# Two-layer transformer: differential attention, squared-ReLU MLP, sigmoid-gated residual, normalised output

A Trainium2 kernel in Tile, and a series of changes to it. Each change is traced through the code, then its result is given.

Each of two layers runs attention over 512 tokens, then an MLP in four chunks of four `up` units followed by `down`, then a gated residual step. A product of `mm3` is built from three float32r matmuls: ScalarE rounds an operand into a high part, VectorE or GpSimd subtracts to get the low part, and TensorE accumulates high-high, high-low and low-high in PSUM. Eight of the sixteen `up` units and every `down` combine quarters of the operands so that seven products do the work of eight. Weights arrive by DMA in 2 `raw` slots and 3 `q` slots and are split into 4 `wh` and 4 `wl` slots; `u` has one slot, `uh` and `ul` four each. Tile derives the semaphores and slot waits from the accesses, and `order` adds scheduling edges on top of them.

## The inputs

The reference program's inputs, by name, type and shape:

~~~text
x: float32 [1, 512, 1024]
p: float32 [2, 1, 512, 256]
t5_table: float32 [32, 16]
w_in_even: float32 [1, 1024, 3072]
w_out_even: float32 [1, 1024, 1024]
lambda_q1: float32 [1, 64]
lambda_k1: float32 [1, 64]
lambda_q2: float32 [1, 64]
lambda_k2: float32 [1, 64]
subln_g: float32 [1, 128]
w_in_odd: float32 [1, 1024, 3072]
w_out_odd: float32 [1, 1024, 1024]
norm_mix_g: float32 [2, 1024]
norm_mlp_g: float32 [2, 1024]
w_mlp_up: float32 [2, 1024, 4096]
w_mlp_down: float32 [2, 4096, 1024]
norm_ple_g: float32 [2, 1024]
w_ple_gate: float32 [2, 1024, 1024]
w_ple_proj: float32 [2, 256, 1024]
final_norm_g: float32 [1024]
~~~

## The kernel

This version passes the check below. Parts that the changes do not touch are left out, as marked.

~~~python
import math
from contextlib import ExitStack
from itertools import chain
import numpy as np
import concourse.bass as bass
import concourse.tile as tile
from concourse import mybir
from concourse.masks import make_identity
from concourse._compat import with_exitstack
F32 = mybir.dt.float32
F32R = mybir.dt.float32r
I32 = mybir.dt.int32
AF = mybir.ActivationFunctionType
ALU = mybir.AluOpType
AX = mybir.AxisListType
P = 128
D = 1024
S = 512
KT = D // P
QT = S // P
HD = 64
FF = 4 * D
PLE = 256
DEPTH = 2
NORM_EPS = 1e-6
SUBLN_EPS = 1e-5
LAMBDA_INIT = 0.8 - 0.6 * math.exp(-0.3 * 0)
BIG = 1e30
UL = 640
LOAD = (3, 1)
SHIFT = 96
COMBINE = ((0,), (1,), (2, 3), ())
WARM = 10
PVLAG = 2
GROUPS = ((2, 3, 0, 1), (0, 1, 2, 3))
SEVEN = {(1, 0), (1, 1), (1, 2), (2, 0), (2, 1), (2, 2), (3, 0), (3, 1)}
def _bucket(dist):
    n = np.maximum(dist, 0)
    nf = np.maximum(n, 1).astype(np.float32)
    large = 16 + (np.log(nf / np.float32(16)) / np.float32(math.log(8.0)) * np.float32(16)).astype(np.int32)
    return np.where(n < 16, n, np.minimum(large, 31))
# ... lines 42 to 61 left out
):
    nc = tc.nc
    uid = [0]
    def nm(s):
        uid[0] += 1
        return f"{s}_{uid[0]}"
    cpool = ctx.enter_context(tc.tile_pool(name="cpool", bufs=1))
    dpool = ctx.enter_context(tc.tile_pool(name="dpool", bufs=1, space=bass.MemoryType.DRAM))
    wpool = ctx.enter_context(tc.tile_pool(name="wpool", bufs=2))
    apool = ctx.enter_context(tc.tile_pool(name="apool", bufs=8))
    spool = ctx.enter_context(tc.tile_pool(name="spool", bufs=8))
    psum = ctx.enter_context(tc.tile_pool(name="psum", bufs=2, space=bass.MemoryType.PSUM))
    def const(shape, name, dtype=F32):
        return cpool.tile(shape, dtype, tag=name, name=name)
    T_BUFS = {"rs0": 1, "rs1": 1, "e": 5, "tmp": 1, "tmp2": 3}
    mix = []
    def t2k(tag, pool=None, dtype=F32):
        return (pool or (mix[0] if tag in ("tmp", "tmp2") else spool)).tile([P, S], dtype, tag=tag, name=nm(tag), bufs=T_BUFS.get(tag, 2))
    def col(name="c"):
        return mix[1].tile([P, 6], F32, tag="col", name=nm(name), bufs=10)
    PS_BUFS = {"mm": 2, "sc": 2, "tp": 2, "pv": 2}
    def ps(tag):
        return psum.tile([P, S], F32, tag=tag, name=nm(tag), bufs=PS_BUFS[tag])
    wide = ["mm", "mm", "sc", "sc", "tp", "tp", "pv", "pv"]
    wide_i = [0]
    def ps_wide():
        t = ps(wide[wide_i[0] % 8])
        wide_i[0] += 1
        return t
    lo_eng = [nc.gpsimd]
    def wload(src):
        raw = wpool.tile([P, src.shape[-1]], F32, tag="raw", name=nm("raw"), bufs=2)
        load[:] = [nc.sync.dma_start(raw, src).ins]
        return raw
    load = []
    def wsplit(raw, i, nk, n, pool=None):
        bufs = 4
        hi = (pool or wpool).tile([P, nk, n], F32R, tag="wh", name=nm("wh"), bufs=bufs)
        lo = (pool or wpool).tile([P, nk, n], F32R, tag="wl", name=nm("wl"), bufs=bufs)
# ... lines 101 to 111 left out
    def block(src, nk, n):
        raw = wload(src)
        return [wsplit(raw, i, nk, n) for i in range(src.shape[-1] // (nk * n))]
    warm_end = []
    def mm3(acc, lh, ll, rh, rl, start, stop, again=False):
        mm = nc.tensor.matmul(acc, lh, rh, start=start, stop=False, skip_group_check=again)
        if warm_end:
            order(mm.ins, warm_end.pop())
        nc.tensor.matmul(acc, lh, rl, start=False, stop=False, skip_group_check=again)
        return mm.ins, nc.tensor.matmul(acc, ll, rh, start=False, stop=stop, skip_group_check=again).ins
    def lin(acc, wh, wl, ahl, k0, nk, start=True, stop=True):
        for k in range(nk):
            ah, al = ahl[k0 + k]
            mm3(acc, wh[:, k], wl[:, k], ah, al, start and k == 0, stop and k == nk - 1)
    def lin_units(accs, ws, ahl, k0, nk, outer):
        pairs = [(i, k) for k in range(nk) for i in range(len(accs))] if outer else \
            [(i, k) for i in range(len(accs)) for k in range(nk)]
        for i, k in pairs:
            ah, al = ahl[k0 + k]
            mm3(accs[i], ws[i][0][:, k], ws[i][1][:, k], ah, al, k == 0, k == nk - 1)
            yield 2.0
    def run(units):
        for _ in units:
            pass
    LEAD = 8.0
    def interleave(units, total, steps):
        spent, at = -LEAD, 0
        for cost in units:
            spent += cost
            while at < len(steps) and at * (total - LEAD) < spent * len(steps):
                steps[at]()
                at += 1
        for step in steps[at:]:
            step()
    last_split, last_lo = [], []
    def split_tile(src, scale=None, bufs=8, behind=()):
        hi = apool.tile([P, S], F32R, tag="hi", name=nm("hi"), bufs=bufs)
        lo = apool.tile([P, S], F32R, tag="lo", name=nm("lo"), bufs=bufs)
        if scale is None:
            a = nc.scalar.activation(hi, src, AF.Copy)
            b = nc.vector.tensor_tensor(lo, src, hi.bitcast(F32), op=ALU.subtract)
            for later, earlier in zip((a, b), behind):
                order(later.ins, earlier)
        else:
            last_split[:] = [nc.scalar.activation(hi, src, AF.Copy, scale=scale).ins]
            last_lo[:] = [nc.vector.scalar_tensor_tensor(lo, src, scale, hi.bitcast(F32), op0=ALU.mult, op1=ALU.subtract).ins]
        return hi, lo
# ... lines 159 to 168 left out
    nc.vector.memset(eps_s, SUBLN_EPS)
    def rsqrt(y, t, mean, eps, eps_t, scale=1.0, tables=None):
        ln = nc.scalar.activation(y, mean, AF.Ln, bias=eps_t, scale=scale)
        if tables is not None:
            order(ln.ins, tables)
        ex = nc.scalar.activation(y, y, AF.Exp, scale=-0.5)
        nc.vector.tensor_tensor(t, y, y, op=ALU.mult)
        nc.vector.scalar_tensor_tensor(t, mean, eps / scale, t, op0=ALU.add, op1=ALU.mult)
        root[:] = [ex.ins, nc.vector.scalar_tensor_tensor(y, t, 3.0 / scale, y, op0=ALU.subtract, op1=ALU.mult).ins]
    root = []
    def use_tables(after):
        ins = nc.scalar.preload_act_table_set("natural_log_exp_and_others").ins
        for a in after:
            order(ins, a)
        return ins
    def order(later, earlier):
        tc.add_manual_dep(
            later, earlier.name,
            mybir.DependencyInfo(mybir.DependencyClass.NoSync, mybir.DependencyReason.DATA),
            reason="activation tables")
    late_add, gate = [], []
    class Norm:
        def __init__(self, kind, layer):
            self.kind, self.layer, self.hl, self.acc, self.adds = kind, layer, {}, None, []
        def done(self, k, stats=True, dma=None, defer=None):
            self.hl[k] = split_tile(h[k], gcol(self.kind, self.layer, k))
            if stats:
                self.stats(k, dma=dma, defer=defer)
        def stats(self, k, after=(), dma=None, defer=None):
            sq = dma if dma is not None and self.acc is not None else t2k("e" if self.acc else f"rs{(self.kind + self.layer) % 2}")
            act = nc.scalar.activation(sq, h[k], AF.Square)
# ... lines 200 to 210 left out
            else:
                add = nc.vector.tensor_tensor(self.acc, self.acc, sq, op=ALU.add)
                self.adds.append(add.ins)
                for a in late_add:
                    order(add.ins, a)
        def finish(self, tables=None, tag="tp"):
            mp = ps(tag)
            hi, lo = t2k("e", dtype=F32R), t2k("e", dtype=F32R)
            nc.scalar.activation(hi, self.acc, AF.Copy)
            nc.vector.tensor_tensor(lo, self.acc, hi.bitcast(F32), op=ALU.subtract)
            nc.tensor.matmul(mp, ones_r, hi, start=True, stop=False)
            nc.tensor.matmul(mp, ones_r, lo, start=False, stop=True)
            rsqrt(self.acc, t2k("e"), mp, NORM_EPS, eps_n, tables=tables)
            return self.acc
        def parts(self):
            return [self.hl[k] for k in range(KT)]
    def newton(y, x, t):
        nc.vector.tensor_tensor(t, y, y, op=ALU.mult)
        nc.vector.scalar_tensor_tensor(t, t, -0.5, x, op0=ALU.mult, op1=ALU.mult)
        nc.vector.scalar_tensor_tensor(y, t, 1.5, y, op0=ALU.add, op1=ALU.mult)
    def rsqrt_cols(dst, x, t):
        nc.vector.tensor_scalar(dst.bitcast(I32), x.bitcast(I32), 1, None, op0=ALU.arith_shift_right)
        nc.vector.tensor_scalar(
            dst.bitcast(I32), dst.bitcast(I32), -1, 0x5F3759DF, op0=ALU.mult, op1=ALU.add)
        for _ in range(3):
            newton(dst, x, t)
    def tok_cols(rstd):
        rp = ps("tp")
        for t in range(QT):
            nc.tensor.transpose(rp[:, t * P:(t + 1) * P], rstd[:, t * P:(t + 1) * P], ident)
        rc = mix[1].tile([P, QT], F32, tag="rcol", name=nm("rcol"), bufs=2)
        nc.vector.tensor_scalar(rc, rp.rearrange("p (t c) -> p t c", c=P)[:, :, 0], -0.5, None, op0=ALU.mult)
        return rc
    hall = const([P, KT, S], "h")
    h = [hall[:, k] for k in range(KT)]
    def gcol(kind, layer, k):
        j = 16 * kind + 8 * layer + k
        return gcols[:, j:j + 1]
# ... lines 249 to 256 left out
    raw0 = wpool.tile([P, 2 * KT * P], F32, tag="raw", name=nm("raw"), bufs=2)
    raw0v = raw0.rearrange("p (i k c) -> p i k c", i=2, k=KT)
    src0 = w_in[0, 0].rearrange("p (i k c) -> p i k c", i=2, k=KT)
    blk0 = [tuple(wpool.tile([P, KT, P], F32R, tag=t, name=nm(t), bufs=4) for t in ("wh", "wl")) for _ in range(2)]
# ... lines 261 to 273 left out
    urow = dpool.tile([2, 16, UL], F32, tag="urow", name="urow")
    def prepare():
        a, b, c, d = (mix[0].tile([P, S], F32, tag="bias", name=nm("prep"), bufs=4) for _ in range(4))
# ... lines 277 to 299 left out
    pjd = dpool.tile([DEPTH, KT, P, S], F32, tag="pjd", name="pjd")
    def ple_units(layer):
        raw = wpool.tile([P, 2 * KT * P], F32, tag="raw", name=nm("raw"), bufs=2)
# ... lines 303 to 305 left out
        for c in range(2):
            wh, wl = wsplit(raw, c, 2, 512)
            for i in range(4):
# ... lines 309 to 316 left out
                t = mix[0].tile([P, S], F32, tag="bias", name=nm("pjt"), bufs=4) if i % 2 else t2k("tmp2")
# ... lines 318 to 322 left out
    KLB = 2
    kl_i = [0]
    def mixer(layer, norm, nxt):
        st = ExitStack()
        mpool = st.enter_context(tc.tile_pool(name=f"mpool{layer}", bufs=2))
        small = st.enter_context(tc.tile_pool(name=f"small{layer}", bufs=2))
        mix[:] = [mpool, small]
        klz = [[mpool.tile([P, S], F32R, tag=f"klz{s}{x}", name=nm("klz"), bufs=1) for x in range(KLB)]
# ... lines 331 to 334 left out
        NSLOT = 13
        pth = [mpool.tile([P, NSLOT, P], F32R, tag=f"pth{i}", name=nm("pth"), bufs=1) for i in range(2)]
        ptl = [mpool.tile([P, NSLOT, P], F32R, tag=f"ptl{i}", name=nm("ptl"), bufs=1) for i in range(2)]
# ... lines 338 to 340 left out
        keep = [] if layer else [small.tile([P, S + 8], F32, tag=f"keep{x}", name=nm("keep"), bufs=1) for x in range(2)]
        keep_i = [0]
        if keep:
            diag = mpool.tile([P, S], F32, tag="diag", name=nm("diag"), bufs=1)
# ... lines 345 to 350 left out
        def statistics():
            if not layer:
                for k in range(KT):
                    norm.stats(k, last_split)
            stat["rstd"] = norm.finish(use_tables(sig_tail) if layer else None)
        nblk = [0]
        def next_block():
            nblk[0] += 1
            return w_in[layer, nblk[0] - 1]
        first = []
        lead_in = ["sc", "sc", "mm", "mm", "pv", "tp"]
        oT = [mpool.tile([P, S], F32, tag=f"o{k}", name=nm("o"), bufs=1) for k in range(KT)]
        def project(g, cur):
# ... lines 364 to 366 left out
            v = mpool.tile([P, QT, 512], F32R, tag="v", name=nm("v"), bufs=2)
# ... lines 368 to 422 left out
            def evacuate(isq, i, acc, qk, qscale):
# ... lines 424 to 428 left out
                if isq:
                    qq = [mpool.tile([P, S], F32R, tag="qq", name=nm("qq"), bufs=5) for _ in ends]
# ... lines 431 to 437 left out
                khs = [mpool.tile([P, S], F32R, tag="kh", name=nm("kh"), bufs=5) for _ in ends]
                kl_i[0] += 1
                def copies(which):
                    for s in which:
                        a, b = ends[s]
                        nc.scalar.activation(khs[s][a], f[a], AF.Copy)
                        nc.scalar.activation(khs[s][b], f[a], AF.Copy)
                    for s in which:
                        a = ends[s][0]
                        nc.vector.tensor_tensor(kls[s][a], f[a], khs[s][a].bitcast(F32), op=ALU.subtract)
# ... lines 448 to 461 left out
        def scores(hd, i):
            q, kh, kl = hd
            n = max(256, P * (i + 1))
            sp = ps("sc")
            qs = slice(i * P, (i + 1) * P)
            nc.tensor.matmul(sp[:, 0:n], q[:, qs], kh[:, 0:n], start=True, stop=False)
            nc.tensor.matmul(sp[:, 0:n], q[:, qs], kl[:, 0:n], start=False, stop=True)
            return sp
        def load_bias(slot):
            bt = mpool.tile([P, S], F32, tag="bias", name=nm("bias"), bufs=4)
            src = bass.AP(tensor=urow.tensor, offset=urow.offset + (layer * 16 + slot) * UL + 1, ap=[[1, P], [1, S]])
            nc.sync.dma_start(bt, src)
            return bt
        def soft(hd, bt, i, mn, s):
            n = P * (i + 1)
            sp = scores(hd, i)
            e = t2k("e")
            nc.vector.tensor_tensor_reduce(
                e[:, 0:n], sp[:, 0:n], bt[:, 0:n][:, ::-1], op0=ALU.add, op1=ALU.min,
                scale=1.0, scalar=3e38, accum_out=mn)
            nc.scalar.activation(e[:, 0:n], e[:, 0:n], AF.Exp, scale=-1.0, bias=mn, accum_out=s)
            return e
        def transpose(e, i):
            tp = ps("tp")
            for j in range(i + 1):
                nc.tensor.transpose(tp[:, j * P:(j + 1) * P], e[:, j * P:(j + 1) * P], ident)
            return tp
        def transposed(tp, i, pt):
            n = P * (i + 1)
            src = tp[:, 0:n].rearrange("p (j c) -> p j c", c=P)
            dh = pth[pt][:, i:i + 3 * i + 1:3, :]
            dl = ptl[pt][:, i:i + 3 * i + 1:3, :]
            a = nc.scalar.activation(dh, src, AF.Copy)
            evicts[:] = [a.ins, nc.vector.tensor_tensor(dl, src, dh.bitcast(F32), op=ALU.subtract).ins]
# ... lines 496 to 507 left out
        def attend(g, kind, v, heads):
            LAG = 3
# ... lines 510 to 573 left out
            def subnorm(x):
                o = oT[2 * g + x]
                hi, rs, lo = squares.pop(x)
                mp = ps("pv")
                nc.tensor.matmul(mp, ones_r, hi, start=True, stop=False)
                nc.tensor.matmul(mp, ones_r, lo, start=False, stop=True)
                rsqrt(rs, t2k("tmp2"), mp, SUBLN_EPS, eps_s, scale=float(D // P))
                nc.vector.scalar_tensor_tensor(o, o, gsub, rs, op0=ALU.mult, op1=ALU.mult)
            def step(n):
                m = n - LAG
                evict = lambda: None
                if 0 <= m < QT * nh:
                    tp = transpose(ready.pop(m), m % QT)
                    evict = lambda: transposed(tp, m % QT, pts[m // QT])
                if n < QT * nh:
                    ready[n] = weights(n // QT, n % QT, evict)
                else:
                    evict()
                m = n - LAG - PVLAG
                if m >= 0 and m % QT == QT - 1 and m // QT < nh:
                    combine(m // QT)
                m -= 3
                if kind == "diff" and m >= 0 and m % QT == QT - 1 and m // QT < nh:
                    subnorm(m // QT)
            return [(lambda n=n: step(n)) for n in range(QT * nh + LAG + PVLAG + 3 * (kind == "diff"))]
        groups = GROUPS[layer]
        tiles = [2 * g + d for g in groups for d in range(2)]
        ohl = []
        def spread(units, every):
            for x, cost in enumerate(units):
                if x % every == 0 and len(ohl) < 6:
                    ohl.append(split_tile(oT[tiles[len(ohl)]]))
                yield cost
        def out_first(behind=()):
            for c in range(4):
                blk = block(w_outa[layer, c], 6, P)
                accs = [ps("mm") for _ in range(2)]
                for k, i in [(k, i) for k in range(6) for i in range(2)] if c == 0 else \
                        [(k, i) for i in range(2) for k in range(6)]:
                    if k == len(ohl):
                        ohl.append(split_tile(oT[tiles[k]], behind=behind if k else ()))
                    mm3(accs[i], blk[i][0][:, k], blk[i][1][:, k], *ohl[k], k == 0, k == 5)
                    yield 2.0
# ... lines 617 to 620 left out
        for n, g in enumerate(groups[1:]):
            steps = attend(*cur)
            cur = []
            if layer == 0 and n == 2:
                interleave(chain(ple_units(0), project(g, cur)), 132.0, steps)
            else:
# ... lines 627 to 632 left out
        for c, (wh, wl) in enumerate(block(w_outb[layer], 2, 512)):
            for i in range(4):
                acc = ps_wide()
                cs = slice(i * P, (i + 1) * P)
                lin(acc, wh[:, :, cs], wl[:, :, cs], ohl, 6, 2)
                nc.vector.tensor_tensor(h[4 * c + i], h[4 * c + i], acc, op=ALU.add)
                nxt.done(4 * c + i)
        st.close()
    HW = S // 2
    T1, B11, T3, B21, B22, T2, T4 = range(7)
    A22, A11, A21, A12 = range(4)
    part_d = dpool.tile([DEPTH, QT, P, D], F32, tag="part", name="part")
    def mlp(layer, fpool, norm, nxt):
        ahl = norm.parts()
        rstd, hidden, combos, nat, low, high = [], {}, [], [], [], []
        NCH = 4
        def quarter(dtype=F32):
            return fpool.tile([P, 2, S], dtype, tag="q", name=nm("q"), bufs=3)
        def differences(u):
            nc.vector.tensor_tensor(u[:, 0], u[:, 0], u[:, 1], op=ALU.subtract)
            nc.vector.tensor_tensor(u[:, 1], u[:, 3], u[:, 1], op=ALU.subtract)
            nc.vector.scalar_tensor_tensor(u[:, 3], u[:, 0], -1.0, u[:, 3], op0=ALU.mult, op1=ALU.subtract)
            nc.vector.scalar_tensor_tensor(u[:, 2], u[:, 3], -1.0, u[:, 2], op0=ALU.mult, op1=ALU.subtract)
        def combine_inputs(m):
            u = quarter().rearrange("p a c -> p (a c)").rearrange("p (a c) -> p a c", a=4)
            for j in range(2):
                k = 2 * m + j
                nc.scalar.activation(
                    u[:, 2 * j:2 * j + 2].rearrange("p a c -> p (a c)"), h[k], AF.Copy, scale=gcol(1, layer, k))
            differences(u)
            hi, lo = (fpool.tile([P, SHIFT * (not m and t == "th") + 4 * HW], F32R, tag=f"{t}{m}", name=nm(t), bufs=1)[:, -4 * HW:]
                      .rearrange("p (a c) -> p a c", a=4) for t in ("th", "tl"))
            nc.scalar.activation(hi, u, AF.Copy)
            nc.vector.tensor_tensor(lo, u, hi.bitcast(F32), op=ALU.subtract)
            (h0, l0), (h1, l1) = ahl[2 * m], ahl[2 * m + 1]
            left, right = slice(0, HW), slice(HW, S)
            combos.append({T1: (hi[:, 0], lo[:, 0]), T3: (hi[:, 1], lo[:, 1]), T4: (hi[:, 2], lo[:, 2]), T2: (hi[:, 3], lo[:, 3]),
                           B11: (h0[:, left], l0[:, left]), B21: (h1[:, left], l1[:, left]), B22: (h1[:, right], l1[:, right])})
        def split(src, pair=None):
            hi, lo = pair or [wpool.tile([P, 2, S], F32R, tag=t, name=nm(t), bufs=4) for t in ("wh", "wl")]
            high[:] = [nc.scalar.activation(hi, src, AF.Copy).ins]
            low[:] = [nc.vector.tensor_tensor(lo, src, hi.bitcast(F32), op=ALU.subtract).ins]
            return hi, lo
        def up_products(ch, c, u):
            rv = wload(w_up[layer, 4 * ch + c]).rearrange("p (s c) -> p s c", s=4)
            s13, s24, one = quarter(), quarter(), quarter(F32R)
            nc.vector.tensor_tensor(s13, rv[:, A22:A11 + 1], rv[:, A21:A21 + 1].to_broadcast([P, 2, S]), op=ALU.add)
            nc.vector.tensor_tensor(s24[:, 0], s13[:, 0], rv[:, A11], op=ALU.add)
            nc.vector.tensor_tensor(s24[:, 1], s24[:, 0], rv[:, A12], op=ALU.add)
            w41 = split(rv[:, A22:A11 + 1])
            w2 = split(rv[:, A12:A12 + 1], (one[:, 0:1], one[:, 1:2]))
            for a in last_snap:
                order(high[0], a)
            last_snap.clear()
            w24 = split(s24)
            for a in snapped:
                order(high[0], a)
            w13 = split(s13)
            run0, first, second = (ps_wide()[:, 0:HW] for _ in range(3))
            snaps = [t2k(f"rs{layer % 2}"), t2k("e")]
            def product(acc, w, x, t, start, stop):
                for k in range(4):
                    cols = slice(k * P, k * P + P)
                    mm3(acc, w[0][:, x, cols], w[1][:, x, cols], *combos[k][t], start and k == 0, stop and k == 3, again=not start)
            def snap(x, acc):
                t = snaps[x // 2][:, (x % 2) * HW:(x % 2) * HW + HW]
                snapped[:] = [nc.scalar.activation(t, acc, AF.Copy).ins]
                return t
            left, right = rstd[0][:, 0:HW], rstd[0][:, HW:S]
            product(run0, w41, 1, B11, True, True)
            s1 = snap(0, run0)
            product(first, w2, 0, B21, True, True)
            product(run0, w24, 0, T2, False, True)
            s2 = snap(1, run0)
            nc.vector.tensor_tensor(u[:, B11], first, s1, op=ALU.add)
            product(second, w13, 0, T1, True, True)
            r5 = snap(2, second)
            product(run0, w13, 1, T3, False, True)
            s3 = snap(3, run0)
            product(second, w24, 1, B22, False, True)
            nc.vector.tensor_tensor(u[:, B22], s3, r5, op=ALU.add)
            nc.vector.scalar_tensor_tensor(u[:, B22], u[:, B22], 0.0, right, op0=ALU.min, op1=ALU.mult)
            nc.vector.tensor_tensor(u[:, T3], second, s2, op=ALU.add)
            top, bottom = (u[:, x:x + 2].rearrange("p a c -> p (a c)") for x in (B11, B21))
            chain = [nc.vector.scalar_tensor_tensor(top, top, 0.0, rstd[0], op0=ALU.max, op1=ALU.mult).ins]
            chain.append(nc.scalar.activation(top, top, AF.Square, scale=0.5).ins)
            product(run0, w41, 0, T4, False, True)
            chain.append(nc.vector.scalar_tensor_tensor(u[:, B21], run0, 0.0, left, op0=ALU.min, op1=ALU.mult).ins)
            chain.append(nc.scalar.activation(bottom, bottom, AF.Square, scale=0.5).ins)
            return chain
        def up(ch, c):
            if (ch, c) not in SEVEN:
                blk = block(w_up[layer, 4 * ch + c], KT, P)
                accs = [ps_wide() for _ in range(2)]
                run(lin_units(accs, blk, ahl, 0, KT, ch == 0 and c == 0))
                if not rstd:
                    rstd.append(norm.finish(use_tables(sig_tail) if layer == 0 else None))
            uh, ul = (fpool.tile([P, 7, HW], F32R, tag=t, name=nm(t), bufs=4) for t in ("uh", "ul"))
            u = fpool.tile([P, 7, HW], F32, tag="u", name=nm("u"), bufs=1)
            if (ch, c) in SEVEN:
                chain = up_products(ch, c, u)
            else:
                chain = []
                for i, acc in enumerate(accs):
                    ui = u[:, B11 + 2 * i:B11 + 2 * i + 2].rearrange("p a c -> p (a c)")
                    chain.append(nc.vector.scalar_tensor_tensor(ui, acc, 0.0, rstd[0], op0=ALU.max, op1=ALU.mult).ins)
                    chain.append(nc.scalar.activation(ui, ui, AF.Square, scale=0.5).ins)
            nc.vector.tensor_tensor(
                u[:, T1:T3 + 1:2], u[:, B11:B22 + 1:3], u[:, T3:T3 + 1].to_broadcast([P, 2, HW]), op=ALU.subtract)
            nc.vector.scalar_tensor_tensor(
                u[:, T2], u[:, T1], -1.0, u[:, B22], op0=ALU.mult, op1=ALU.subtract)
            t4 = nc.vector.scalar_tensor_tensor(
                u[:, T4], u[:, T2], -1.0, u[:, B21], op0=ALU.mult, op1=ALU.subtract)
            for x in (slice(0, 3), slice(3, 7)) if (ch, c) == (0, 3) else (slice(0, 7),):
                nc.scalar.activation(uh[:, x], u[:, x], AF.Copy)
                part = nc.vector.tensor_tensor(ul[:, x], u[:, x], uh[:, x].bitcast(F32), op=ALU.subtract)
            hidden[ch, c] = (uh, ul, part.ins, chain[0], chain[3], t4.ins)
        def load_parts():
            for t in range(QT):
                x = fpool.tile([P, D], F32, tag=f"tl{t}", name=nm("nat"), bufs=1)
                order(nc.sync.dma_start(x, part_d[layer, t]).ins, load[0])
                nat.append(x)
        def add_state(t):
            for i in range(2):
                tp = ps_wide()
                for k in range(4):
                    nc.tensor.transpose(tp[:, k * P:k * P + P], h[4 * i + k][:, t * P:t * P + P], ident)
                x = nat[t][:, i * S:i * S + S]
                nc.vector.tensor_tensor(x, x, tp, op=ALU.add)
        def turn(i, t, banks):
            for k in range(4):
                x, y = (t, k) if layer < DEPTH - 1 else (k, t)
                nc.tensor.transpose(banks[x][:, y * P:y * P + P], nat[t][:, i * S + k * P:i * S + k * P + P], ident)
            if layer < DEPTH - 1:
                to = hall[:, 4 * i:4 * i + 4, t * P:t * P + P]
                nc.vector.tensor_tensor(to, to, banks[t].rearrange("p (k c) -> p k c", k=4), op=ALU.add)
        def turned(i, banks):
            for k in range(4):
                if layer < DEPTH - 1:
                    nxt.done(4 * i + k)
                else:
                    nxt.hl[4 * i + k] = split_tile(banks[k], gcol(2, layer, 4 * i + k))
        def squares(i, t):
            nc.scalar.activation(t2k("e"), nat[t][:, i * S:i * S + S], AF.Square, accum_out=ssq[0][:, i, t:t + 1])
        ssq, last_snap, snapped = [], [], []
        def down(ch):
            first, last = ch == 0, ch == NCH - 1
            src = w_down[layer, ch].rearrange("p (b s a c) -> p b s a c", b=2, s=4, a=2)
            raws = [wpool.tile([P, 2 * KT * P], F32, tag="raw", name=nm("raw"), bufs=2).rearrange("p (s a c) -> p s a c", s=2, a=2)
                    for _ in range(2)]
            wts = [{A22: raws[0][:, 0], A21: raws[0][:, 1], A11: raws[1][:, 0], A12: raws[1][:, 1]},
                   {a: quarter() for a in (A11, A22, A21)}]
            def fetch(b, a):
                load[:] = [nc.sync.dma_start(wts[b][a], src[:, b, a]).ins]
            for b in range(2):
                for a in (A22, A21, A11):
                    fetch(b, a)
            fetch(0, A12)
            parts, banks = {}, {}
            adding = {} if first else dict(accum_op=ALU.add)
            def take(b, a, key):
                parts[key, b] = split(wts[b][a])
            def put(b, a, c):
                return nc.vector.tensor_tensor(wts[b][a], wts[b][a], wts[b][c], op=ALU.add).ins
            def product(key, b, t, bank, tag=None, rows=False):
                start = bank not in banks
                if start:
                    banks[bank] = [ps(tag) if last else ps_wide() for _ in range(2)]
                wh, wl = parts[key, b]
                pairs = [(m, x) for x in range(2) for m in range(2)] if rows else [(m, x) for m in range(2) for x in range(2)]
                for m, x in pairs:
                    uh, ul = hidden[ch, 2 * b + m][:2]
                    tk = slice(x * P, x * P + P)
                    mm3(banks[bank][x], uh[:, t, tk], ul[:, t, tk], wh[:, m], wl[:, m], start and m == 0, b == 1 and m == 1,
                        again=key in "637")
            def collect(bank, i, js, sign, add=True):
                for x in range(2):
                    e = t2k("e")
                    nc.scalar.activation(e, banks[bank][x], AF.Copy, scale=sign)
                    for j in js:
                        to = nat[2 * j + x][:, i * S:i * S + S] if last else part_d[layer, 2 * j + x, :, i * S:i * S + S]
                        (nc.gpsimd if add else nc.sync).dma_start(to, e, **(dict(accum_op=ALU.add) if add else {}))
            def settle(bank, i, js, op=ALU.add):
                for j in js:
                    for x in range(2):
                        to = nat[2 * j + x][:, i * S:i * S + S]
                        nc.vector.tensor_tensor(to, to, banks[bank][x], op=op)
                        if layer == DEPTH - 1:
                            squares(i, 2 * j + x)
            after = hidden[ch, 3][2]
            take(0, A22, "4")
            take(0, A11, "1")
            put(0, A22, A21)
            take(0, A22, "5")
            if first:
                take(0, A12, "2")
            take(1, A11, "1")
            take(1, A22, "4")
            product("4", 0, T4, "4", "mm")
            product("1", 0, B11, "0", "tp")
            product("5", 0, T1, "2", "sc")
            if first:
                product("2", 0, B21, "1", "mm")
            s2a = put(0, A22, A11)
            if first:
                order(s2a, hidden[ch, 3][5])
            take(0, A22, "6")
            product("1", 1, B11, "0")
            collect("0", 0, (0,), 1.0, ch > 0)
            order(put(1, A22, A21), after)
            take(1, A22, "5")
            if first:
                after = low[0]
            product("4", 1, T4, "4")
            if last:
                settle("4", 1, (0,), ALU.subtract)
            s2b = put(1, A22, A11)
            if not first:
                take(0, A12, "2")
            take(1, A22, "6")
            product("6", 0, T2, "0")
            order(put(1, A21, A11), after if first else s2b)
            wts[1][A12] = quarter()
            fetch(1, A12)
            order(put(0, A21, A11), after)
            product("5", 1, T1, "2")
            if last:
                settle("2", 1, (1,), ALU.subtract)
            product("6", 1, T2, "0")
            if first or last:
                collect("0", 0, (1,), 1.0, last)
            else:
                held = fpool.tile([P, 7, HW], F32, tag="u", name=nm("held"), bufs=1)[:, 0:4].rearrange("p (x a) c -> p x (a c)", x=2)
                for x in range(2):
                    nc.scalar.activation(held[:, x], banks["0"][x], AF.Copy)
            take(0, A21, "7")
            if not first:
                product("2", 0, B21, "1", "mm")
            take(1, A21, "7")
            product("7", 0, T3, "0")
            take(1, A12, "2")
            product("7", 1, T3, "0")
            if last:
                settle("0", 1, (0, 1), ALU.subtract)
            else:
                u3 = [t2k("e") for _ in range(2)]
                for e, acc in zip(u3, banks["0"]):
                    last_snap[:] = [nc.scalar.activation(e, acc, AF.Copy).ins]
                for j, bank in ((1, "2"), (0, "4")):
                    for x in range(2):
                        e = t2k("e") if j else u3[x]
                        nc.vector.scalar_tensor_tensor(e, banks[bank][x], -1.0, u3[x], op0=ALU.mult, op1=ALU.subtract)
                        (nc.sync if first else nc.gpsimd).dma_start(part_d[layer, 2 * j + x, :, S:D], e, **adding)
            s4a = put(0, A22, A12)
            if not first:
                order(s4a, s2b)
            take(0, A22, "3")
            product("2", 1, B21, "1")
            if last:
                settle("1", 0, (0,))
                right = [ps(t) for t in ("pv", "pv", "tp", "tp")]
                for t in range(2):
                    turn(1, t, right)
            else:
                collect("1", 0, (0,), 1.0)
            put(1, A22, A12)
            take(1, A22, "3")
            product("3", 0, B22, "2")
            if last:
                for t in range(2, QT):
# ... lines 903 to 905 left out
                n = (4, 256) if layer < DEPTH - 1 else (2, S)
                gate.append(wsplit(raw, 0, *n))
                gate.append(wsplit(raw, 1, *n))
            product("3", 1, B22, "2", rows=last)
            if first:
                collect("2", 0, (1,), 1.0)
            elif not last:
                for x in range(2):
                    e = t2k("e")
                    nc.vector.tensor_tensor(e, held[:, x], banks["2"][x], op=ALU.add)
                    nc.gpsimd.dma_start(part_d[layer, 2 + x, :, 0:S], e, accum_op=ALU.add)
            if not last:
                return
            left = [ps(t) for t in (("mm", "mm", "pv", "pv") if layer < DEPTH - 1 else ("mm", "mm", "pv", "pv"))]
            for t in range(2):
                turn(0, t, left)
            def rest():
                settle("2", 0, (1,))
                for t in range(2, QT):
                    turn(0, t, left)
                turned(0, left)
            return rest
        for ch in range(NCH):
            for c in range(4):
                up(ch, c)
                if ch == 0:
                    for m in COMBINE[c]:
                        combine_inputs(m)
                if (ch, c) == LOAD:
                    load_parts()
                if layer == DEPTH - 1 and ch == NCH - 1 and c in (1, 2):
                    for t in range(2):
                        add_state(2 * c - 2 + t)
            if ch == NCH - 1:
                pj = []
                for x in range(4):
                    t = fpool.tile([P, 2, S], F32, tag=f"th{x}", name=nm("pj"), bufs=1)
                    for y in range(2):
                        pj.append(t[:, y])
                if layer == DEPTH - 1:
                    gb = fpool.tile([P, 7, HW], F32, tag="u", name=nm("gb"), bufs=1).rearrange("p a c -> p (a c)")[:, 0:D]
                    ssq.append(fpool.tile([P, 2, QT], F32, tag="ssqn", name=nm("ssqn"), bufs=1))
            rest = down(ch)
        for x, t in enumerate(pj):
            nc.sync.dma_start(t, pjd[layer, x])
# ... lines 951 to 953 left out
        nc.sync.dma_start(gb, bass.AP(tensor=final_norm_g.tensor, offset=final_norm_g.offset, ap=[[0, P], [1, D]]))
        return pj, rest, quarter, nat, gb, ssq[0]
    def ple_t(layer, norm, nxt, pj, rest, quarter):
        ahl = norm.hl
        accs = [[ps(t) for _ in range(2)] for t in ("tp", "sc")]
        def contract(c, half, blk):
            wh, wl = blk
            for i, acc in enumerate(accs[c]):
                for k in range(4):
                    ah, al = ahl[4 - 4 * half + k]
                    cols = slice(i * P, i * P + P)
                    mm3(acc, wh[:, k, cols], wl[:, k, cols], ah, al, half == 0 and k == 0, half == 1 and k == 3)
        def close(c, rstd):
            for i, acc in enumerate(accs[c]):
                k = 2 * c + i
                gt = quarter()[:, 0]
                nc.vector.tensor_tensor(gt, acc, rstd, op=ALU.mult)
                sg = nc.scalar.activation(gt, gt, AF.Sigmoid, scale=-0.5)
                sig_tail[:] = [sg.ins]
                nc.vector.tensor_tensor(gt, gt, pj[k], op=ALU.mult)
                nc.vector.tensor_tensor(h[k], h[k], gt, op=ALU.add)
                nxt.done(k)
# ... lines 976 to 985 left out
        for c in range(2, 4):
            accs.append([ps("pv" if c == 2 else "mm") for _ in range(2)])
            raw = wload(w_gate[layer, c])
            for half in range(2):
                contract(c, half, wsplit(raw, half, 4, 256))
            if c == 3:
                close(2, rstd)
                ahead.append(block(w_in[layer + 1, 0], KT, P))
                close(3, rstd)
    def ple_final(layer, fpool, norm, pj, rest, quarter, hk, gb, ssqn):
        ahl = norm.hl
        ssq = [fpool.tile([P, 3], F32, tag=f"ssq{t}", name=nm("ssq"), bufs=1) for t in range(QT)]
        scaled = []
        def finish(t, r, left, right):
            scaled[:] = [nc.scalar.activation(hk[t][:, 0:512], hk[t][:, 0:512], AF.Copy, scale=r).ins]
            nc.vector.scalar_tensor_tensor(
                hk[t][:, 512:1024], hk[t][:, 512:1024], r, gb[:, 512:1024], op0=ALU.mult, op1=ALU.mult)
            if right is None:
                left.dma_start(out[0, t * P:(t + 1) * P, :], hk[t])
            else:
                left.dma_start(out[0, t * P:(t + 1) * P, 0:512], hk[t][:, 0:512])
                right.dma_start(out[0, t * P:(t + 1) * P, 512:1024], hk[t][:, 512:1024])
        def spare(src):
            hi, lo = (fpool.tile([P, 7, HW], F32R, tag=t, name=nm(t), bufs=4)[:, 0:4].rearrange("p a c -> p (a c)")
                      .rearrange("p (a c) -> p a c", a=2) for t in ("uh", "ul"))
            src = src.rearrange("p (a c) -> p a c", a=2)
            nc.scalar.activation(hi, src, AF.Copy)
            nc.vector.tensor_tensor(lo, src, hi.bitcast(F32), op=ALU.subtract)
            return hi, lo
        tags = iter(["tp", "tp", "sc", "sc", "mm", "mm", "pv", "pv", "tp"])
        rcol = []
        for c in range(2):
# ... lines 1018 to 1024 left out
            def contract(t, b, i):
                tk = slice(t * P, (t + 1) * P)
                c0, n = parts[t][i]
                wh, wl = gw[b]
                for k in range(2):
                    ah, al = ahl[(2 * b + k + 4) % KT]
                    mm3(accs[t][i][:, 0:n], ah[:, tk], al[:, tk], wh[:, k, c0:c0 + n], wl[:, k, c0:c0 + n],
                        b == 0 and k == 0, b == 3 and k == 1)
            if c == 0:
# ... lines 1034 to 1038 left out
                mean, rc, w = (fpool.tile([P, QT], F32, tag=f"rc{x}", name=nm("rc"), bufs=1) for x in range(3))
# ... lines 1040 to 1042 left out
            for t in range(QT):
# ... lines 1044 to 1064 left out
                m, r, w = (fpool.tile([P, 1], F32, tag="fin", name=nm("fin"), bufs=6) for _ in range(3))
# ... lines 1066 to 1080 left out
    for layer in range(DEPTH):
# ... lines 1082 to 1084 left out
        with tc.tile_pool(name=f"fpool{layer}", bufs=1) as fpool:
# ... lines 1086 to 1092 left out
def _pack(w, rows, c0, n, subs, split_rows=False):
    t = np.stack([w[r * P:(r + 1) * P, c0:c0 + n] for r in rows], axis=1)
    if split_rows:
        t = t.reshape(P, subs, len(rows) // subs, n)
    else:
        t = t.reshape(P, len(rows), subs, n // subs).transpose(0, 2, 1, 3)
    return t.reshape(P, -1)
def _pack4(w, r0, c0):
    t = w[r0 * P:(r0 + 8) * P, c0:c0 + 2 * P].reshape(4, 2, P, 2, P)
    return np.stack([t[:, j, :, i].transpose(1, 0, 2) for i, j in ((1, 1), (0, 0), (1, 0), (0, 1))], axis=1).reshape(P, -1)
def _pack_down(w, r0):
    t = w[r0 * P:(r0 + 8) * P].reshape(2, 2, 2, P, 2, S)
    return np.stack([t[:, :, j, :, i].transpose(2, 0, 1, 3) for i, j in ((1, 1), (0, 0), (1, 0), (0, 1))], axis=2).reshape(P, -1)
# ... lines 1106 to 1150 left out
_OUTS = [((1, S, D), "float32")]
def kernel(**inputs):
# ... lines 1153 to 1157 left out
    for name, a in _feeds({n: np.asarray(v) for n, v in inputs.items()}).items():
        arrays[f"in_{name}_dram"] = a
        args.append(nc.dram_tensor(f"in_{name}_dram", a.shape, mybir.dt.from_np(a.dtype), kind="ExternalInput").ap())
    for i, (shape, dtype) in enumerate(_OUTS):
        dt = mybir.dt.from_np(np.dtype(dtype))
        args.append(nc.dram_tensor(f"out_{i}_dram", shape, dt, kind="ExternalOutput").ap())
# ... lines 1164 to 1168 left out
~~~

## The check

Each version is built for the chip and then run in the instruction-level simulator with its race detector on. The run must end, and the outputs must be finite and agree with the reference within bounds. A version can fail by a data race (a PSUM bank conflict among them), a semaphore race, a deadlock, NaN or inf, wrong values, a read of memory that it has not written, or a refusal by the build. The simulator fills memory that was never written with NaN and refuses most reads of bytes that still belong to an earlier tile. Tile gives a tile its slot at its first write; tiles of one tag take their slots in the order in which the code first writes them, while other ready work may be reordered; a deadlock over slots is found when the kernel is built.

## Change 1, to the kernel above

~~~diff
--- before.py
+++ after.py
@@ -685,8 +685,6 @@
                 order(high[0], a)
             last_snap.clear()
             w24 = split(s24)
-            for a in snapped:
-                order(high[0], a)
             w13 = split(s13)
             run0, first, second = (ps_wide()[:, 0:HW] for _ in range(3))
             snaps = [t2k(f"rs{layer % 2}"), t2k("e")]
@@ -696,7 +694,7 @@
                     mm3(acc, w[0][:, x, cols], w[1][:, x, cols], *combos[k][t], start and k == 0, stop and k == 3, again=not start)
             def snap(x, acc):
                 t = snaps[x // 2][:, (x % 2) * HW:(x % 2) * HW + HW]
-                snapped[:] = [nc.scalar.activation(t, acc, AF.Copy).ins]
+                nc.scalar.activation(t, acc, AF.Copy)
                 return t
             left, right = rstd[0][:, 0:HW], rstd[0][:, HW:S]
             product(run0, w41, 1, B11, True, True)
@@ -774,7 +772,7 @@
                     nxt.hl[4 * i + k] = split_tile(banks[k], gcol(2, layer, 4 * i + k))
         def squares(i, t):
             nc.scalar.activation(t2k("e"), nat[t][:, i * S:i * S + S], AF.Square, accum_out=ssq[0][:, i, t:t + 1])
-        ssq, last_snap, snapped = [], [], []
+        ssq, last_snap = [], []
         def down(ch):
             first, last = ch == 0, ch == NCH - 1
             src = w_down[layer, ch].rearrange("p (b s a c) -> p b s a c", b=2, s=4, a=2)
@@ -851,7 +849,7 @@
                 take(0, A12, "2")
             take(1, A22, "6")
             product("6", 0, T2, "0")
-            order(put(1, A21, A11), after if first else s2b)
+            order(put(1, A21, A11), s2b)
             wts[1][A12] = quarter()
             fetch(1, A12)
             order(put(0, A21, A11), after)
@@ -884,8 +882,7 @@
                         nc.vector.scalar_tensor_tensor(e, banks[bank][x], -1.0, u3[x], op0=ALU.mult, op1=ALU.subtract)
                         (nc.sync if first else nc.gpsimd).dma_start(part_d[layer, 2 * j + x, :, S:D], e, **adding)
             s4a = put(0, A22, A12)
-            if not first:
-                order(s4a, s2b)
+            order(s4a, s2b)
             take(0, A22, "3")
             product("2", 1, B21, "1")
             if last:
~~~

The change drops `snapped` and its ordering of `w24`'s copy, and in `down` orders both `put(1, A21, A11)` and `s4a` behind `s2b` in every chunk. Two things are to be checked: whether `w24`'s copy, free of `snapped`, still gets its `wh` slot without blocking an earlier `snap`, and whether the edges from `s2b` form no cycle with the slots of `wl` and `q`.

Each `up_products` takes three of the 4 `wh` slots, for `w41`, `w24` and `w13`; `w2` lives in `one`. The next unit's `w41` takes the fourth slot, so its `w24` waits for an earlier tile. The first to come free is `w13`, after `product(run0, w13, 1, T3, False, True)`. At most `snap(2, second)` and `snap(3, run0)` are open then. They read banks that these products have filled and write an `e` tile that `w24` does not touch, so on ScalarE the copy may stand on either side of them and no snap waits for it.

`s2b = put(1, A22, A11)` overwrites what `take(1, A22, "5")` reads. In chunk 0 that take's `wl` tile is eighth, and its slot comes once the first four tiles have been read by their products; later it is seventh and needs three. Nothing there reads `s4a` or `put(1, A21, A11)`. The 3 `q` slots hold A11, A22 and A21. `put(1, A21, A11)` is the last reader of A11, so `fetch(1, A12)` follows `s2b`, and `s2b` never needs A12.

Verdict: it passes the check.

Result: the version passed the check.

## Change 2, to the kernel above

~~~diff
--- before.py
+++ after.py
@@ -689,7 +689,7 @@
                 order(high[0], a)
             w13 = split(s13)
             run0, first, second = (ps_wide()[:, 0:HW] for _ in range(3))
-            snaps = [t2k(f"rs{layer % 2}"), t2k("e")]
+            snaps = [t2k(f"rs{layer % 2}"), one[:, 1].bitcast(F32)]
             def product(acc, w, x, t, start, stop):
                 for k in range(4):
                     cols = slice(k * P, k * P + P)
@@ -707,6 +707,8 @@
             nc.vector.tensor_tensor(u[:, B11], first, s1, op=ALU.add)
             product(second, w13, 0, T1, True, True)
             r5 = snap(2, second)
+            while rounds:
+                rounds.pop()()
             product(run0, w13, 1, T3, False, True)
             s3 = snap(3, run0)
             product(second, w24, 1, B22, False, True)
@@ -743,9 +745,15 @@
                 u[:, T2], u[:, T1], -1.0, u[:, B22], op0=ALU.mult, op1=ALU.subtract)
             t4 = nc.vector.scalar_tensor_tensor(
                 u[:, T4], u[:, T2], -1.0, u[:, B21], op0=ALU.mult, op1=ALU.subtract)
-            for x in (slice(0, 3), slice(3, 7)) if (ch, c) == (0, 3) else (slice(0, 7),):
+            def round(x):
                 nc.scalar.activation(uh[:, x], u[:, x], AF.Copy)
-                part = nc.vector.tensor_tensor(ul[:, x], u[:, x], uh[:, x].bitcast(F32), op=ALU.subtract)
+                return nc.vector.tensor_tensor(ul[:, x], u[:, x], uh[:, x].bitcast(F32), op=ALU.subtract)
+            if (ch, c) in SEVEN and (ch, c + 1) in SEVEN:
+                part = round(slice(0, 3))
+                rounds.append(lambda: round(slice(3, 7)))
+            else:
+                for x in (slice(0, 3), slice(3, 7)) if (ch, c) == (0, 3) else (slice(0, 7),):
+                    part = round(x)
             hidden[ch, c] = (uh, ul, part.ins, chain[0], chain[3], t4.ins)
         def load_parts():
             for t in range(QT):
@@ -774,6 +782,7 @@
                     nxt.hl[4 * i + k] = split_tile(banks[k], gcol(2, layer, 4 * i + k))
         def squares(i, t):
             nc.scalar.activation(t2k("e"), nat[t][:, i * S:i * S + S], AF.Square, accum_out=ssq[0][:, i, t:t + 1])
+        rounds = []
         ssq, last_snap, snapped = [], [], []
         def down(ch):
             first, last = ch == 0, ch == NCH - 1
@@ -805,10 +814,12 @@
                     tk = slice(x * P, x * P + P)
                     mm3(banks[bank][x], uh[:, t, tk], ul[:, t, tk], wh[:, m], wl[:, m], start and m == 0, b == 1 and m == 1,
                         again=key in "637")
-            def collect(bank, i, js, sign, add=True):
+            def collect(bank, i, js, sign, add=True, behind=None):
                 for x in range(2):
                     e = t2k("e")
-                    nc.scalar.activation(e, banks[bank][x], AF.Copy, scale=sign)
+                    a = nc.scalar.activation(e, banks[bank][x], AF.Copy, scale=sign)
+                    if behind is not None:
+                        order(a.ins, behind)
                     for j in js:
                         to = nat[2 * j + x][:, i * S:i * S + S] if last else part_d[layer, 2 * j + x, :, i * S:i * S + S]
                         (nc.gpsimd if add else nc.sync).dma_start(to, e, **(dict(accum_op=ALU.add) if add else {}))
@@ -838,20 +849,22 @@
                 order(s2a, hidden[ch, 3][5])
             take(0, A22, "6")
             product("1", 1, B11, "0")
-            collect("0", 0, (0,), 1.0, ch > 0)
             order(put(1, A22, A21), after)
+            low6 = low[0]
             take(1, A22, "5")
+            collect("0", 0, (0,), 1.0, ch > 0, high[0])
             if first:
                 after = low[0]
             product("4", 1, T4, "4")
             if last:
                 settle("4", 1, (0,), ALU.subtract)
             s2b = put(1, A22, A11)
+            order(low6, s2b)
             if not first:
                 take(0, A12, "2")
             take(1, A22, "6")
             product("6", 0, T2, "0")
-            order(put(1, A21, A11), after if first else s2b)
+            order(put(1, A21, A11), s2b)
             wts[1][A12] = quarter()
             fetch(1, A12)
             order(put(0, A21, A11), after)
~~~

The change keeps two snaps in `one[:, 1]`, defers part of some `uh`/`ul` rounding to the next `up_products`, and reorders `collect`, `low6` and `put(1, A21, A11)`. Two things are to be checked: whether the deferred `round` can finish with the old `u` before its single slot is rewritten, and whether `low6` can wait for `s2b` given the order of first writes in `wl`.

`round(slice(0, 3))` has already opened `uh` and `ul`, and the deferred call reads a finished `u` and fills their other four parts. The next write of `u[:, B11]` waits for that call's copy and subtraction, which wait for nothing of the new unit. That place holds.

`low6` is the subtraction of `take(0, A22, "6")`, in chunk 0 the seventh first write of `wl`; that of `take(1, A22, "5")` is the eighth. `s2b = put(1, A22, A11)` overwrites what the eighth reads, so it follows the eighth. The eighth follows the seventh by tag order, and `order(low6, s2b)` puts the seventh behind `s2b`: a closed circle. `put(1, A21, A11)` waits with it, so A11, A22 and A21 keep all 3 `q` slots, `fetch(1, A12)` gets none, and both `raw` slots stay held.

The snaps in `one[:, 1].bitcast(F32)` play no part in this: the circle closes in chunk 0, and no unit of chunk 0 is in `SEVEN`.

Verdict: it deadlocks.

Result: the version deadlocked.

~~~text
DeadlockException: Deadlock detected!
Tile pj_938_5502 (needed by I-5857, InstDMACopy from kernel.py::963) is waiting for a slot of tag 'th0' of pool 'fpool0' (bufs=1); all of that tag's slots are held by th_557_3031.
Tile pj_939_5503 (needed by I-5859, InstDMACopy from kernel.py::963) is waiting for a slot of tag 'th1' of pool 'fpool0' (bufs=1); all of that tag's slots are held by th_570_3114.
Tile pj_940_5504 (needed by I-5861, InstDMACopy from kernel.py::963) is waiting for a slot of tag 'th2' of pool 'fpool0' (bufs=1); all of that tag's slots are held by th_583_3197.
Tile pj_941_5505 (needed by I-5863, InstDMACopy from kernel.py::963) is waiting for a slot of tag 'th3' of pool 'fpool0' (bufs=1); all of that tag's slots are held by th_586_3208.
[cut]
~~~

## Change 3, on top of change 1

~~~diff
--- before.py
+++ after.py
@@ -803,10 +803,12 @@
                     tk = slice(x * P, x * P + P)
                     mm3(banks[bank][x], uh[:, t, tk], ul[:, t, tk], wh[:, m], wl[:, m], start and m == 0, b == 1 and m == 1,
                         again=key in "637")
-            def collect(bank, i, js, sign, add=True):
+            def collect(bank, i, js, sign, add=True, behind=None):
                 for x in range(2):
                     e = t2k("e")
-                    nc.scalar.activation(e, banks[bank][x], AF.Copy, scale=sign)
+                    a = nc.scalar.activation(e, banks[bank][x], AF.Copy, scale=sign)
+                    if behind is not None:
+                        order(a.ins, behind)
                     for j in js:
                         to = nat[2 * j + x][:, i * S:i * S + S] if last else part_d[layer, 2 * j + x, :, i * S:i * S + S]
                         (nc.gpsimd if add else nc.sync).dma_start(to, e, **(dict(accum_op=ALU.add) if add else {}))
@@ -834,22 +836,23 @@
             s2a = put(0, A22, A11)
             if first:
                 order(s2a, hidden[ch, 3][5])
-            take(0, A22, "6")
             product("1", 1, B11, "0")
-            collect("0", 0, (0,), 1.0, ch > 0)
             order(put(1, A22, A21), after)
             take(1, A22, "5")
+            collect("0", 0, (0,), 1.0, ch > 0, high[0])
             if first:
                 after = low[0]
             product("4", 1, T4, "4")
             if last:
                 settle("4", 1, (0,), ALU.subtract)
             s2b = put(1, A22, A11)
+            take(0, A22, "6")
+            order(low[0], s2b)
             if not first:
                 take(0, A12, "2")
             take(1, A22, "6")
             product("6", 0, T2, "0")
-            order(put(1, A21, A11), s2b)
+            order(put(1, A21, A11), after if first else s2b)
             wts[1][A12] = quarter()
             fetch(1, A12)
             order(put(0, A21, A11), after)
@@ -882,7 +885,8 @@
                         nc.vector.scalar_tensor_tensor(e, banks[bank][x], -1.0, u3[x], op0=ALU.mult, op1=ALU.subtract)
                         (nc.sync if first else nc.gpsimd).dma_start(part_d[layer, 2 * j + x, :, S:D], e, **adding)
             s4a = put(0, A22, A12)
-            order(s4a, s2b)
+            if not first:
+                order(s4a, s2b)
             take(0, A22, "3")
             product("2", 1, B21, "1")
             if last:
~~~

The change moves `take(0, A22, "6")` after `s2b`, orders its subtraction behind `s2b`, places one `collect` behind the copy of `take(1, A22, "5")`, and restores two earlier edges. Two things are to be checked: whether the edge from `s2b` to `low[0]` agrees with the first-write order of `wl`, and whether `collect` reads bank `"0"` before product `"6"` adds to it.

The code now writes the `wl` tile of `take(1, A22, "5")` first and that of `take(0, A22, "6")` after it; in chunk 0 they are seventh and eighth. `s2b` overwrites `wts[1][A22]` and so follows the seventh. `order(low[0], s2b)` puts the eighth behind `s2b`, which is also the tag's order. The eighth tile's slot comes from a tile that an earlier product has read, such as `product("2", 0, B21, "1", "mm")`, which needs neither. `wts[0][A22]` is not written between `s2a` and the moved take, so the "6" operand keeps its value.

`collect("0", 0, (0,), 1.0, ch > 0, high[0])` stands after `product("1", 1, B11, "0")` and before `product("6", 0, T2, "0")`. Tile therefore makes its copies wait for the first and makes the second wait for the copies. `high[0]` is the copy of `take(1, A22, "5")`, which reads `wts[1][A22]` and no bank, so the extra edge only delays the read. The two restored edges lead from earlier instructions to later ones that write other buffers, and close no ring.

Verdict: it passes the check.

Result: the version passed the check.

## Change 4, to the kernel above

~~~diff
--- before.py
+++ after.py
@@ -685,8 +685,6 @@
                 order(high[0], a)
             last_snap.clear()
             w24 = split(s24)
-            for a in snapped:
-                order(high[0], a)
             w13 = split(s13)
             run0, first, second = (ps_wide()[:, 0:HW] for _ in range(3))
             snaps = [t2k(f"rs{layer % 2}"), t2k("e")]
@@ -707,6 +705,8 @@
             nc.vector.tensor_tensor(u[:, B11], first, s1, op=ALU.add)
             product(second, w13, 0, T1, True, True)
             r5 = snap(2, second)
+            while rounds:
+                rounds.pop()()
             product(run0, w13, 1, T3, False, True)
             s3 = snap(3, run0)
             product(second, w24, 1, B22, False, True)
@@ -743,9 +743,15 @@
                 u[:, T2], u[:, T1], -1.0, u[:, B22], op0=ALU.mult, op1=ALU.subtract)
             t4 = nc.vector.scalar_tensor_tensor(
                 u[:, T4], u[:, T2], -1.0, u[:, B21], op0=ALU.mult, op1=ALU.subtract)
-            for x in (slice(0, 3), slice(3, 7)) if (ch, c) == (0, 3) else (slice(0, 7),):
+            def round(x):
                 nc.scalar.activation(uh[:, x], u[:, x], AF.Copy)
-                part = nc.vector.tensor_tensor(ul[:, x], u[:, x], uh[:, x].bitcast(F32), op=ALU.subtract)
+                return nc.vector.tensor_tensor(ul[:, x], u[:, x], uh[:, x].bitcast(F32), op=ALU.subtract)
+            if (ch, c) in SEVEN and (ch, c + 1) in SEVEN:
+                part = round(slice(0, 3))
+                rounds.append(lambda: round(slice(3, 7)))
+            else:
+                for x in (slice(0, 3), slice(3, 7)) if (ch, c) == (0, 3) else (slice(0, 7),):
+                    part = round(x)
             hidden[ch, c] = (uh, ul, part.ins, chain[0], chain[3], t4.ins)
         def load_parts():
             for t in range(QT):
@@ -774,6 +780,7 @@
                     nxt.hl[4 * i + k] = split_tile(banks[k], gcol(2, layer, 4 * i + k))
         def squares(i, t):
             nc.scalar.activation(t2k("e"), nat[t][:, i * S:i * S + S], AF.Square, accum_out=ssq[0][:, i, t:t + 1])
+        rounds = []
         ssq, last_snap, snapped = [], [], []
         def down(ch):
             first, last = ch == 0, ch == NCH - 1
~~~

The change removes the ordering of `w24`'s copy behind `snapped` and defers rounding of `u[:, 3:7]` to the next `up_products` when both units are in `SEVEN`. Two things are to be checked: whether the deferred `round` can read the old `u` before the next unit's first write takes its only slot, and whether every `uh` and `ul` is complete before `down` reads it.

`round(slice(0, 3))` writes parts 0 to 2 of `uh` and `ul` in its own call, so both have their first write before `rounds.append(lambda: round(slice(3, 7)))` stores the rest. The lambda keeps the `u` of its own call of `up`. In the next call `u[:, B11]` stands before `rounds.pop()()`, and tag `u` has one slot, so that write waits for the old tile's last readers. These are a ScalarE copy and a VectorE subtraction on finished values. They need no bank, snap or slot of the new unit, run ahead, and free the slot. `w24`'s copy needs only `s24` and a `wh` slot, so dropping its edge adds no wait.

The deferral needs `(ch, c + 1)` in `SEVEN`: units (1, 0), (1, 1), (2, 0), (2, 1) and (3, 0). Each is followed by an `up_products`, which empties `rounds`. Units (1, 2), (2, 2), (3, 1) and all others round their seven parts inside their own call. When `down(ch)` is traced the list is empty, and all 4 `uh` and 4 `ul` tiles hold seven written parts.

Verdict: it passes the check.

Result: the version passed the check.

## Change 5, on top of change 4

~~~diff
--- before.py
+++ after.py
@@ -685,15 +685,18 @@
                 order(high[0], a)
             last_snap.clear()
             w24 = split(s24)
+            for a in snapped:
+                order(high[0], a)
             w13 = split(s13)
             run0, first, second = (ps_wide()[:, 0:HW] for _ in range(3))
-            snaps = [t2k(f"rs{layer % 2}"), t2k("e")]
+            halves = t2k(f"rs{layer % 2}")
+            snaps = [halves[:, 0:HW], halves[:, HW:S], u[:, B22], halves[:, 0:HW]]
             def product(acc, w, x, t, start, stop):
                 for k in range(4):
                     cols = slice(k * P, k * P + P)
                     mm3(acc, w[0][:, x, cols], w[1][:, x, cols], *combos[k][t], start and k == 0, stop and k == 3, again=not start)
             def snap(x, acc):
-                t = snaps[x // 2][:, (x % 2) * HW:(x % 2) * HW + HW]
+                t = snaps[x]
                 snapped[:] = [nc.scalar.activation(t, acc, AF.Copy).ins]
                 return t
             left, right = rstd[0][:, 0:HW], rstd[0][:, HW:S]
@@ -858,10 +861,10 @@
                 take(0, A12, "2")
             take(1, A22, "6")
             product("6", 0, T2, "0")
-            order(put(1, A21, A11), after if first else s2b)
+            order(put(1, A21, A11), s2b if first else low[0])
             wts[1][A12] = quarter()
             fetch(1, A12)
-            order(put(0, A21, A11), after)
+            order(put(0, A21, A11), s2b if first else after)
             product("5", 1, T1, "2")
             if last:
                 settle("2", 1, (1,), ALU.subtract)
~~~

The change restores the `snapped` edge, keeps the snaps in `halves` and `u[:, B22]` instead of an `e` tile, and alters the edges on two `put` calls. Two things are to be checked: whether `snap(2)`, writing the new `u`, can wait for the deferred `round` of the old one without deadlock, and whether `s1` is consumed before `s3` overwrites `halves[:, 0:HW]`.

`r5 = snap(2, second)` is now a ScalarE write into `u[:, B22]` of the new tile, and `u` has one slot. The old tile is held by `round(slice(3, 7))`, popped right after the snap in the code. Its copy and subtraction read a finished `u` and fill parts of `uh` and `ul` that already have slots, so they wait for neither `second` nor any product. Tile issues both, frees the slot, and the snap and the write of `u[:, B11]` follow. The restored edge starts at a snap of an earlier unit, which needs nothing from this one.

`s1` and `s3` are the same bytes. `nc.vector.tensor_tensor(u[:, B11], first, s1, op=ALU.add)` stands before `s3 = snap(3, run0)`, so Tile makes the overwrite wait for that read. `s2` keeps the other half, and `r5` is added in place, element on element. In `down`, `s2b` and `low[0]`, the subtraction of `take(1, A22, "6")`, stand before the puts they order and read neither put's result.

Verdict: it passes the check.

Result: the version passed the check.

## Change 6, on top of change 4

~~~diff
--- before.py
+++ after.py
@@ -694,7 +694,7 @@
                     mm3(acc, w[0][:, x, cols], w[1][:, x, cols], *combos[k][t], start and k == 0, stop and k == 3, again=not start)
             def snap(x, acc):
                 t = snaps[x // 2][:, (x % 2) * HW:(x % 2) * HW + HW]
-                snapped[:] = [nc.scalar.activation(t, acc, AF.Copy).ins]
+                nc.scalar.activation(t, acc, AF.Copy)
                 return t
             left, right = rstd[0][:, 0:HW], rstd[0][:, HW:S]
             product(run0, w41, 1, B11, True, True)
@@ -781,7 +781,7 @@
         def squares(i, t):
             nc.scalar.activation(t2k("e"), nat[t][:, i * S:i * S + S], AF.Square, accum_out=ssq[0][:, i, t:t + 1])
         rounds = []
-        ssq, last_snap, snapped = [], [], []
+        ssq, last_snap = [], []
         def down(ch):
             first, last = ch == 0, ch == NCH - 1
             src = w_down[layer, ch].rearrange("p (b s a c) -> p b s a c", b=2, s=4, a=2)
@@ -858,10 +858,10 @@
                 take(0, A12, "2")
             take(1, A22, "6")
             product("6", 0, T2, "0")
-            order(put(1, A21, A11), after if first else s2b)
+            order(put(1, A21, A11), s2b if first else low[0])
             wts[1][A12] = quarter()
             fetch(1, A12)
-            order(put(0, A21, A11), after)
+            order(put(0, A21, A11), s2b if first else after)
             product("5", 1, T1, "2")
             if last:
                 settle("2", 1, (1,), ALU.subtract)
~~~

The change deletes the `snapped` list and orders the two `put` calls on `A21` behind `s2b` in the first chunk, and behind `low[0]` and `after` otherwise. Two things are to be checked: whether no code left in `up_products` or `down` reads `snapped`, and whether the new edges into `put(1, A21, A11)` leave the `q` slot for `fetch(1, A12)` reachable.

In the version it starts from, `snapped` occurred in two printed places: `snapped[:] = [nc.scalar.activation(t, acc, AF.Copy).ins]` and `ssq, last_snap, snapped = [], [], []`. One stored into the list and the other created it; no printed line of `up_products` or `down` read it. Both go. `snap` still issues the same ScalarE copy and returns `t`, so Tile's edges from the bank's matmuls to the copy and from the copy to its readers are unchanged.

The three `q` slots hold A11, A22 and A21 of `wts[1]`, and `fetch(1, A12)` needs a fourth tile. The last reader of A11 is `put(1, A21, A11)`. In chunk 0 it waits for `s2b`, which needs only A22, A11 and the finished `take(1, A22, "5")`. Later it waits for `low[0]`, the subtraction of `take(1, A22, "6")`, ninth in `wl`. That needs five earlier tiles released, and "4", "1" and "5" of half 0 with "1" and "4" of half 1 are read by products that use no A12 of half 1. The put runs, A11's slot is freed, and the fetch follows.

Verdict: it passes the check.

Result: the version passed the check.

## Change 7, on top of change 3

~~~diff
--- before.py
+++ after.py
@@ -836,8 +836,10 @@
             s2a = put(0, A22, A11)
             if first:
                 order(s2a, hidden[ch, 3][5])
+            take(0, A22, "6")
             product("1", 1, B11, "0")
             order(put(1, A22, A21), after)
+            low6 = low[0]
             take(1, A22, "5")
             collect("0", 0, (0,), 1.0, ch > 0, high[0])
             if first:
@@ -846,8 +848,7 @@
             if last:
                 settle("4", 1, (0,), ALU.subtract)
             s2b = put(1, A22, A11)
-            take(0, A22, "6")
-            order(low[0], s2b)
+            order(low6, s2b)
             if not first:
                 take(0, A12, "2")
             take(1, A22, "6")
@@ -885,8 +886,7 @@
                         nc.vector.scalar_tensor_tensor(e, banks[bank][x], -1.0, u3[x], op0=ALU.mult, op1=ALU.subtract)
                         (nc.sync if first else nc.gpsimd).dma_start(part_d[layer, 2 * j + x, :, S:D], e, **adding)
             s4a = put(0, A22, A12)
-            if not first:
-                order(s4a, s2b)
+            order(s4a, s2b)
             take(0, A22, "3")
             product("2", 1, B21, "1")
             if last:
~~~

The change moves `take(0, A22, "6")` back before product `"1"`, keeps its subtraction as `low6` ordered behind `s2b`, and orders `s4a` behind `s2b` in every chunk. Two things are to be checked: whether the edge from `s2b` to `s4a` is consistent in the first chunk, and whether `low6` can follow `s2b` given that `take(1, A22, "5")` writes its `wl` tile later in the code.

`s4a = put(0, A22, A12)` writes `wts[0][A22]`, while `s2b = put(1, A22, A11)` writes `wts[1][A22]` and reads nothing that `s4a` makes. The edge between them leads from earlier code to later code in chunk 0 too and closes no ring of its own.

When `low6 = low[0]` runs, the last split was `take(0, A22, "6")`, so `low6` is its subtraction, in chunk 0 the seventh first write of `wl`. The subtraction of `take(1, A22, "5")` is the eighth and reads `wts[1][A22]`. `s2b` overwrites those bytes, so it waits for the eighth. The eighth waits for the seventh, since tiles of one tag are first written in code order. `order(low6, s2b)` makes the seventh wait for `s2b`, which closes the circle.

`after` is the eighth subtraction, so `put(1, A21, A11)` stops as well. A11, A22 and A21 keep all 3 `q` slots and `fetch(1, A12)` gets none. Both `raw` slots stay with `raws`, so the next `wload` stops, and the `th0` to `th3` tiles needed by later units are never released.

Verdict: it deadlocks.

Result: the version deadlocked.

~~~text
DeadlockException: Deadlock detected!
Tile pj_946_5500 (needed by I-5855, InstDMACopy from kernel.py::951) is waiting for a slot of tag 'th0' of pool 'fpool0' (bufs=1); all of that tag's slots are held by th_557_3031.
Tile pj_947_5501 (needed by I-5857, InstDMACopy from kernel.py::951) is waiting for a slot of tag 'th1' of pool 'fpool0' (bufs=1); all of that tag's slots are held by th_570_3114.
Tile pj_948_5502 (needed by I-5859, InstDMACopy from kernel.py::951) is waiting for a slot of tag 'th2' of pool 'fpool0' (bufs=1); all of that tag's slots are held by th_583_3197.
Tile pj_949_5503 (needed by I-5861, InstDMACopy from kernel.py::951) is waiting for a slot of tag 'th3' of pool 'fpool0' (bufs=1); all of that tag's slots are held by th_586_3208.
[cut]
~~~
